# A change to a kernel

A Trainium2 kernel in raw Bass. Each change is traced through the code before it is run; then its result is given, and at the end why.

## The inputs

From the reference program:

~~~python
D_MODEL = 1024
BATCH = 1
SEQ = 256
DEPTH = 2
N_A_LAYERS = DEPTH // 2
N_B_LAYERS = DEPTH - N_A_LAYERS
EPS = 1e-6
PLE_DIM = 256
D_FF = ((8 * D_MODEL // 3 + 255) // 256) * 256
A_KEY_DIM = 128
A_HEADS = D_MODEL // A_KEY_DIM
A_VAL_DIM = D_MODEL // A_HEADS
A_WIDTH = A_HEADS * A_KEY_DIM
A_CHUNK = 64
B_HEADS = 16
B_NOPE = 128
B_ROPE = 64
B_VDIM = 128
B_Q_LORA = 512
B_KV_LORA = 256
Q_BLOCK = 128
ROPE_THETA = 10000.0
HEAD_DIM = 64
MOBA_HEADS = D_MODEL // (2 * HEAD_DIM)
NSA_HEADS = D_MODEL // (2 * HEAD_DIM)
NSA_KV_GROUPS = 2
NSA_HPG = NSA_HEADS // NSA_KV_GROUPS
MOBA_BLOCK = 256
MOBA_TOPK = 3
CMP_LEN = 32
CMP_STRIDE = 16
SLC_BLOCK = 64
SLC_TOPN = 16
WINDOW = 512
Q_CHUNK = 128
RMS_EPS = 1e-6
NEG = -1e9
FORCE_BONUS = 1e4
MOBA_W = MOBA_HEADS * HEAD_DIM
NSA_W = NSA_HEADS * HEAD_DIM
KV_W = NSA_KV_GROUPS * HEAD_DIM
SPLITS = [MOBA_W] * 4 + [NSA_W] + [KV_W] * 6 + [3 * NSA_HEADS] + [NSA_W]
D_IN = sum(SPLITS)
_drawn_inputs = setup_inputs
def setup_inputs(seed=0):
    out = dict(first_inputs(seed))
    for name, value in second_inputs(seed + 1).items():
        if name != "x":
            out[name + "_2"] = value
    return out
def setup_inputs(seed=0):
    import zlib
    import numpy as np
    out = dict(_drawn_inputs(seed))
    spreads = {}
    factors = {'a_out_gain': 4.461,
     'kv_norm_in': 8.0,
     'kv_latent_norm': 8.0,
     'b_q_norm': 8.0,
     'b_ada_2': 2.849,
     'pe_k_2': 8.0}
    for name, (base, spread) in spreads.items():
        noise = np.random.default_rng([zlib.crc32(name.encode()), seed]).standard_normal(out[name].shape)
        drawn = base * np.exp(spread * noise) if base else spread * noise
        out[name] = __import__('jax').numpy.asarray(drawn.astype(out[name].dtype))
    for name, factor in factors.items():
        out[name] = (out[name] * factor).astype(out[name].dtype)
    return out
~~~

## The kernel

This version passes the check below. Parts that the changes do not touch are left out, as marked.

~~~python
import numpy as np
import concourse.bass as bass
from concourse import mybir
F32 = mybir.dt.float32
F32R = mybir.dt.float32r
BF16 = mybir.dt.bfloat16
I32 = mybir.dt.int32
U32 = mybir.dt.uint32
ACT = mybir.ActivationFunctionType
ALU = mybir.AluOpType
AX = mybir.AxisListType
P = 128
# ... lines 13 to 15 left out
KD = D // P
# ... lines 17 to 25 left out
AHEAD = NSLOT - 1
# ... lines 27 to 37 left out
CMP_T = 15
# ... lines 39 to 75 left out
        self.at, self.count, self.last = at, {}, None
# ... lines 77 to 79 left out
        self.last = (sem, n)
# ... lines 81 to 85 left out
        self.last = (sem, self.count[sem.name])
def chunk_table():
    first, n = {}, 0
    sizes = []
    for f, after in ((0, [("hgrn", 16), ("aout", 4)]), (1, [("ple0", 5), ("kvd", 2)]),
                     (2, [("dq", 2), ("kvup", 4), ("uq", 8), ("bout", 8)]), (3, [("ple1", 5)])):
        sizes += [(f"in{f}", 2 * PAIRS), (f"out{f}", PAIRS)] + after
    for l in range(2):
        sizes += [(f"win{l}", 16), (f"wout{l}", 4)]
    for name, size in sizes:
        first[name] = n
        n += size
    return first, n
EPS2, GAIN_C = 52, 53
def build(nc, io, known):
    at = {}
    first, n_chunks = chunk_table()
# ... lines 103 to 106 left out
    for l in range(2):
        used[first[f"win{l}"] + 14], parts[first[f"win{l}"] + 14] = (KD * 24, 0), (1, 0)
        for n in (11, 15):
            parts[first[f"win{l}"] + n] = (2, 2)
# ... lines 111 to 119 left out
    act_steps, dve_steps, pool_steps = sem["act_steps"], sem["dve_steps"], sem["pool_steps"]
    gate_scaled, up_scaled, silu_ready = sem["gate_scaled"], sem["up_scaled"], sem["silu_ready"]
    hidden_ready, hidden_hi, hidden_lo = sem["hidden_ready"], sem["hidden_hi"], sem["hidden_lo"]
    def when(name):
        s, n = known[name] if known else ("pe_groups", 1)
        return sem[s], n
# ... lines 126 to 135 left out
    X = fixed("X", [P, KD, T])
    sq_at = base[0]
    sq = fixed("sq", [P, KD, T])
# ... lines 139 to 156 left out
    small = fixed("small", [P, 64])
# ... lines 158 to 204 left out
    hg_f = [hg_f0, sq]
# ... lines 206 to 219 left out
    sq_f = place("sq_f", [P, KD, T])
    xh2 = place("xh2", [P, KD, T], F32R)
# ... lines 222 to 279 left out
    win = place("win", [P, 2, 16, 2 * CMP_T])
# ... lines 281 to 304 left out
    def g_kv(k):
# ... lines 306 to 324 left out
    def half_columns(c, h):
        return slice(HC * h, HC * h + (used[c][h] or 8)) if c in used else slice(HC * h, HC * (h + 1))
# ... lines 327 to 333 left out
    for m in range(4):
        ITEMS += [("win", m, True, False), ("slc", m, False, True)]
# ... lines 336 to 338 left out
    def _(sp):
# ... lines 340 to 418 left out
        for l in range(2):
            w = io["w_in_2"][l]
            for n, (name, j) in enumerate(WIN):
                if name in ("kskw", "vsvw"):
                    c = first[f"win{l}"] + n
# ... lines 424 to 431 left out
                load(first[f"win{l}"] + n, (KD, width), w[:, OFF[name] + 256 * j:OFF[name] + 256 * j + width])
            load_cols(f"wout{l}", io["w_out_2"][l], 256, D)
        for h in range(2):
            for t in range(TB):
                cols = slice(D // 2 * h, D // 2 * (h + 1))
# ... lines 437 to 440 left out
    def _(pool):
        did = Steps(at)
        nc.gpsimd.memset(ones[:, :], 1.0).then_inc(*did(pool_steps))
        nc.gpsimd.memset(small[:, EPS2:EPS2 + 1], EPS * EPS).then_inc(*did(pool_steps))
# ... lines 445 to 490 left out
        def levels():
# ... lines 492 to 495 left out
            for n, L in enumerate(LEVELS):
                for half, hs in enumerate((slice(0, 4), slice(4, 8))):
# ... lines 498 to 507 left out
            for half, hs in enumerate((slice(0, 4), slice(4, 8))):
# ... lines 509 to 518 left out
        def fold(s):
            pool.wait_ge(*when(("sq", s, 3)))
            G.tensor_tensor(sq[:, 0:4, :], sq[:, 0:4, :], sq[:, 4:8, :], ALU.add).then_inc(*did(pool_steps))
            pool.wait_ge(*did.last)
            G.tensor_tensor(sq[:, 0:2, :], sq[:, 0:2, :], sq[:, 2:4, :], ALU.add).then_inc(*did(pool_steps, ("folded", s)))
# ... lines 524 to 539 left out
        for l in range(2):
            pool.wait_ge(*when(("x", 8 + 2 * l, 3)))
            for z in (kcz, ghr):
                last = nc.gpsimd.memset(z[tuple(slice(None) for _ in z.shape)], 0.0).then_inc(*did(pool_steps))
            nc.gpsimd.memset(small[:, 32:33], 0.0).then_inc(*did(pool_steps, ("zeros", l)))
# ... lines 545 to 550 left out
    def _(act):
        did = Steps(at)
        A = nc.scalar.activation
# ... lines 554 to 564 left out
        def hi(c, it=None, halves=(0, 1)):
            if c >= n_chunks:
                return
            i2 = 0 if it is None else 32 * it
            i4 = 0 if it is None else 4 * it
            for h in halves:
                act.wait_ge(landed[c % NRAW][h], 16 * landings[c][h] + i2)
                if c >= NSLOT and h == 0:
                    act.wait_ge(pe_groups, when(("chunk", c - NSLOT))[1] + i4)
                cols = half_columns(c, h)
                A(w_hi[:, c % NSLOT, cols], w_raw[:, c % NRAW, cols], ACT.Copy).then_inc(*did(hi_ready))
        def high(nu, v, gain, m, xh=xh):
            act.wait_ge(*when(("x", v, m)))
            for k in (2 * m, 2 * m + 1):
                A(xh[:, k, :], X[:, k, :], ACT.Copy, scale=gain(k)).then_inc(*did(act_steps, ("xh", nu, k)))
        def evict(m):
            act.wait_ge(*when(("xin", m)))
            A(X[:, 2 * m:2 * m + 2, :], two(bank[m][:, :]), ACT.Copy).then_inc(*did(act_steps, ("x", 0, m)))
        def norm(nu, v, gain, s, free, late=(), mid=None):
            act.wait_ge(*when(free))
            for m in range(4):
                if free == ("col", 0) and m == 1:
                    evict(1)
                    hi(0, None, [0])
                if free == ("col", 0) and m == 2:
                    evict(3)
                    hi(0, None, [1])
                high(nu, v, gain, m)
                if mid is not None and m == 1:
                    hi(mid)
            if free == ("col", 0):
                hi(1)
            if s is not None:
                if s > 0:
                    act.wait_ge(*when(("sums", s - 1)))
                for m in range(4):
                    A(sq[:, 2 * m:2 * m + 2, :], X[:, 2 * m:2 * m + 2, :], ACT.Square).then_inc(*did(act_steps, ("sq", s, m)))
            for c in late:
                hi(c)
        def root(s):
            act.wait_ge(*when(("sums", s)))
            if s > 0:
                act.wait_ge(*when(("rs", s - 1)))
            A(std[:, :], bank[sums_bank(s)][:, 0:T], ACT.Sqrt, bias=eps[:, :], scale=1.0 / D).then_inc(*did(act_steps, ("std", s)))
        def ffn(f, nu, v, gain, s, free, late=(), aside=None, before_out=None, summed=False, mid=None):
            norm(nu, v, gain, None if summed else s, free, late, mid)
            c = first[f"in{f}"]
            n0 = PAIRS * f
            def pair(c, p, it=None):
                o = 0 if it is None else 2 * it
                hi(c + NSLOT, it)
# ... lines 616 to 619 left out
                hi(c + 1 + NSLOT, it)
# ... lines 621 to 623 left out
            def first_pair():
                hi(c + AHEAD)
                if f:
                    hi(c + NSLOT)
                root(s)
                if f == 0:
                    hi(c + NSLOT)
                hi(c + 1 + NSLOT)
# ... lines 632 to 646 left out
            for q in range(9):
                hi(c + q + NSLOT)
# ... lines 649 to 659 left out
        def bounds(q):
            load_late(q)
            if q == 3:
                act.wait_ge(*when("lb_shift"))
                A(small[:, 16:32], small[:, 0:16], ACT.Exp).then_inc(*did(act_steps, "lb_exp"))
        act.wait_ge(*when("memsets"))
        ffn(0, 0, 0, g_norm(0, 0), 0, ("col", 0), range(2, AHEAD), aside, bounds)
        c0 = first["hgrn"]
        norm(1, 1, g_norm(0, 1), 1, ("chunk", first["out0"] - 1), [c0 - 1 + AHEAD])
        for j in range(4):
            if j != 1:
                hi(c0 + j + AHEAD)
            if j == 0:
                hi(c0 + 1 + AHEAD)
                root(1)
# ... lines 675 to 680 left out
        for j in range(4):
            hi(c0 + 4 + j + AHEAD)
            for h in (2 * j, 2 * j + 1):
                A(hg_a[:, h, :], hg_a[:, h, :], ACT.Ln, bias=lb[:, h:h + 1], scale=oml[:, h:h + 1]).then_inc(*did(act_steps, ("ln", h)))
        def level_exp(n):
            for half, hs in enumerate((slice(0, 4), slice(4, 8))):
                act.wait_ge(*when(("diff", n, half)))
                if n >= 2:
                    act.wait_ge(*when((("lev", n - 2), half)))
                elif n == 1 and half == 0:
                    act.wait_ge(*when(("sums", 1)))
                A(hg_f[n % 2][:, hs, :], hg_a[:, hs, :], ACT.Exp).then_inc(*did(act_steps, ("exp", n, half)))
        level_exp(0)
        for n in range(8):
            if n < 7:
                level_exp(n + 1)
            hi(c0 + 8 + n + AHEAD)
        act.wait_ge(*when(("g", 2)))
        A(hg_g[:, 0:6, :], hg_g[:, 0:6, :], ACT.Sigmoid).then_inc(*did(act_steps, ("gate_sg", 0)))
        for m in range(4):
            act.wait_ge(*when(("o", m)))
            A(sq[:, 2 * m:2 * m + 2, :], two(bank[4 + m][:, :]), ACT.Square).then_inc(*did(act_steps, ("osq", m)))
        for m in range(4):
            act.wait_ge(*when(("osum", m)))
            A(hg_a[:, 2 * m:2 * m + 2, :], two(bank[m][:, :]), ACT.Ln, bias=eps[:, :], scale=1.0 / P).then_inc(*did(act_steps, ("oln", m)))
        for m in range(4):
            act.wait_ge(*when(("oln", m)))
            A(hg_a[:, 2 * m:2 * m + 2, :], hg_a[:, 2 * m:2 * m + 2, :], ACT.Exp, scale=-0.5).then_inc(*did(act_steps, ("ors", m)))
        for m in range(4):
            if m == 3:
                act.wait_ge(*when(("g", 3)))
                A(hg_g[:, 6:8, :], hg_g[:, 6:8, :], ACT.Sigmoid).then_inc(*did(act_steps, ("gate_sg", 3)))
            act.wait_ge(*when(("og", m)))
            A(hg_oh[:, 2 * m:2 * m + 2, :], hg_b[:, 2 * m:2 * m + 2, :], ACT.Copy).then_inc(*did(act_steps, ("oh", m)))
        for j in range(3):
            hi(first["aout"] + j + AHEAD)
        def embedding(l, q):
            if q == 1:
                act.wait_ge(*when(("pt", l)))
                A(pth[:, :, :], pt[:, :, :], ACT.Copy).then_inc(*did(act_steps, ("pth", l)))
            elif l == 0:
                rope_tables()
        ffn(1, 3, 2, g_norm(0, 2), 2, ("chunk", first["hgrn"] + 15), [first["in1"] - 1 + AHEAD], None, lambda q: embedding(0, q))
# ... lines 724 to 756 stand in the diff
        for m in range(4):
            A(sq[:, 2 * m:2 * m + 2, :], X[:, 2 * m:2 * m + 2, :], ACT.Square).then_inc(*did(act_steps, ("sq", 4, m)))
        def latent_squares():
            act.wait_ge(*when("ck"))
            A(sq[:, 0:2, :], ck[:, :, :], ACT.Square).then_inc(*did(act_steps, "cksq"))
        def latent_split(q):
            if q == 1:
                act.wait_ge(*when("cksum"))
                A(std[:, :], bank[2][:, 0:T], ACT.Sqrt, bias=eps[:, :], scale=1.0 / 256).then_inc(*did(act_steps, "ckstd"))
            else:
                act.wait_ge(*when("ckn"))
                A(ckh[:, :, :], ck[:, :, :], ACT.Copy).then_inc(*did(act_steps, "ckh"))
        ffn(2, 6, 4, g_norm(1, 0), 4, ("chunk", first["kvd"] - 1), [first["kvd"] + 1 + AHEAD], latent_squares, latent_split, True, first["kvd"] + AHEAD)
        norm(7, 5, g_norm(1, 1), 5, ("chunk", first["out2"] - 1), [first["dq"] - 1 + AHEAD])
        c0 = first["dq"]
        for j in range(2):
            if j == 0:
                hi(c0 + AHEAD)
                hi(c0 + 1 + AHEAD)
                root(5)
            act.wait_ge(*when(("cq", j)))
            A(sq[:, 2 * j:2 * j + 2, :], cq[:, 2 * j:2 * j + 2, :], ACT.Square).then_inc(*did(act_steps, ("cqsq", j)))
        for u in range(4):
            hi(first["kvup"] + u + AHEAD)
            for b in range(TB):
                act.wait_ge(*when(("v", u, b)))
                A(vb[:, b, 512 * u:512 * u + 512], bank[4 * (u % 2) + 2 + b][:, :], ACT.Copy).then_inc(*did(act_steps, ("vb", u, b)))
            if u == 0:
                act.wait_ge(*when("cqsum"))
                A(std2[:, :], bank[4][:, 0:T], ACT.Sqrt, bias=eps[:, :], scale=1.0 / 512).then_inc(*did(act_steps, "cqstd"))
            if u == 1:
                for j in range(4):
                    act.wait_ge(*when(("cqn", j)))
                    A(cqh[:, j, :], cq[:, j, :], ACT.Copy).then_inc(*did(act_steps, ("cqh", j)))
        for u in range(8 - AHEAD):
            hi(first["uq"] + u + AHEAD)
        def exps(item, b0, s, nm, den):
            act.wait_ge(*when(("max", item)))
            i = item[-1]
            if i >= 3:
                act.wait_ge(*when(("pt", item[:-1] + (i - 3,))))
            for h in range(2):
                for t in range(TB):
                    n = (t + 1) * P
                    if item[0] == "c":
                        src = bank[b0 + h][:, t * P:t * P + n]
                    else:
                        src = bank[b0 + t][:, h * n:(h + 1) * n]
                    A(s[:, h, t * P:t * P + n], src, ACT.Exp, bias=nm[:, 2 * t + h:2 * t + h + 1],
                      accum_out=den[:, 2 * t + h:2 * t + h + 1]).then_inc(*did(act_steps, ("exps", item)))
        def probs_t(item, buf):
            act.wait_ge(*when(("pt", item)))
            A(buf[:, :, :], twin[2][:, :, 0:3 * P], ACT.Copy).then_inc(*did(act_steps, ("ptcopy", item)))
        for i in range(8):
            exps(("b", i), 2 * (i % 2), sB[:, i % 3], nmB[:, i % 3], denB[:, i % 3])
            if i >= 1:
                probs_t(("b", i - 1), ptB[:, (i - 1) % 2])
            if i >= 2:
                act.wait_ge(*when(("ob", i - 2)))
                A(oh[:, 2 * (i - 2):2 * (i - 2) + 2, :], two(bank[6 + i % 2][:, :]), ACT.Copy).then_inc(*did(act_steps, ("oh", "b", i - 2)))
            hi(first["bout"] + i // 2, None, [i % 2])
        probs_t(("b", 7), ptB[:, 1])
        for i in (6, 7):
            act.wait_ge(*when(("ob", i)))
            A(oh[:, 2 * i:2 * i + 2, :], two(bank[6 + i % 2][:, :]), ACT.Copy).then_inc(*did(act_steps, ("oh", "b", i)))
        for j in range(1, 7):
            hi(first["bout"] + j + AHEAD)
        ffn(3, 8, 6, g_norm(1, 2), 6, ("chunk", first["dq"] + 1), [first["in3"] - 1 + AHEAD], None, lambda q: embedding(1, q))
        ple(1, 9, 7, 7)
        def squares(v, s):
            for m in range(4):
                act.wait_ge(*when(("x", v, m)))
                if m == 0:
                    act.wait_ge(*when(("sums", s - 1)))
                A(sq[:, 2 * m:2 * m + 2, :], X[:, 2 * m:2 * m + 2, :], ACT.Square).then_inc(*did(act_steps, ("sq", s, m)))
            root(s)
# ... lines 833 to 838 stand in the diff
                squares(v, s)
                hi(first["win1"] + 1)
            for k in range(KD):
                act.wait_ge(*when(("xn", l, k)))
                A(xh[:, k, :], sq[:, k, :], ACT.Identity, bias=mods[:, l, k:k + 1]).then_inc(*did(act_steps, ("xh", nu, k)))
            c0 = first[f"win{l}"]
# ... lines 845 to 852 stand in the diff
            for n, (name, j) in enumerate(WIN):
                if n < 15:
                    hi(c0 + n + AHEAD)
                if name == "gl":
                    act.wait_ge(*when(("hid", l)))
                    A(gh[:, 0:60], bank[3][0:DH, 0:60], ACT.Gelu_apprx_tanh).then_inc(*did(act_steps, ("gelu", l)))
                if name in ("zm", "zn"):
                    act.wait_ge(*when(("win", l, n)))
                    z = zm if name == "zm" else zn
                    A(z[:, 2 * j:2 * j + 2, :], two(bank[n % 8][:, :]), ACT.Silu).then_inc(*did(act_steps, ("z", l, n)))
                if name == "gl":
                    act.wait_ge(*when(("win", l, n)))
                    A(gates_f[:, :], bank[n % 8][0:24, 0:T], ACT.Sigmoid).then_inc(*did(act_steps, ("gates_f", l)))
            act.wait_ge(*when(("gates_t", l)))
            A(gates[:, :, :], two(bank[5][:, 0:64])[:, :, 0:24], ACT.Copy).then_inc(*did(act_steps, ("gates", l)))
            def tail(i):
                item = ("c", l, i)
                if ITEMS[i][0] != "cmp":
                    return probs_t(item, ptC[:, i % 2])
                act.wait_ge(*when(("pt", item)))
                A(ptK[:, :], bank[4][:, 0:T], ACT.Copy).then_inc(*did(act_steps, ("ptcopy", item)))
            def y_hi(i):
                kind, m, start, stop = ITEMS[i]
                if stop:
                    k = m if kind == "moba" else 4 + m
                    act.wait_ge(*when(("y", l, k)))
                    A(xh[:, k, :], yC[:, k % 2, :], ACT.Copy).then_inc(*did(act_steps, ("yh", l, k)))
            for i, (kind, m, start, stop) in enumerate(ITEMS):
                if kind == "cmp":
                    act.wait_ge(*when(("max", ("c", l, i))))
                    A(sC[:, i % 3, 0, 0:T], sC[:, i % 3, 0, 0:T], ACT.Exp).then_inc(*did(act_steps, ("exps", ("c", l, i))))
                else:
                    exps(("c", l, i), 2 * (i % 2), sC[:, i % 3], nmC[:, i % 3], denC[:, i % 3])
                if i == 1:
                    hi(first[f"wout{l}"] + 2)
                elif 2 <= i < 4:
                    hi(first[f"wout{l}"] + 3, None, [i - 2])
# ... lines 890 to 896 left out
            A(small[:, EPS2 - 1:EPS2], small[:, EPS2:EPS2 + 1], ACT.Sqrt).then_inc(*did(act_steps))
            s += 1
            for j in range(4):
                act.wait_ge(*when(("wout", l, j)))
                A(sq[:, 2 * j:2 * j + 2, :], two(bank[j][:, :]), ACT.Square).then_inc(*did(act_steps, ("sq", s, j)))
            if l == 0:
                root(s)
                hi(first[f"wout{l}"] + 4)
        act.wait_ge(*when("sumsT"))
        A(stdT[:, :], bank[4][:, 0:TB], ACT.Sqrt, bias=eps[:, :], scale=1.0 / D).then_inc(*did(act_steps, "stdT"))
    @block.tensor
    def _(pe):
        did = Steps(at)
# ... lines 910 to 927 left out
        def sums(s):
# ... lines 929 to 931 left out
            for k in range(tiles):
                pe.wait_ge(*when(("folded", s) if s in FOLDED else ("sq", s, k // 2)))
                last = mm(bank[b][:, 0:T], ones[:, :], sq[:, k, :], start=(k == 0), stop=(k == tiles - 1))
            last.then_inc(*did(pe_groups, ("sums", s)))
            release[b] = ("std", s)
        def sums_pair(s, m, sq=sq):
# ... lines 938 to 940 left out
            pe.wait_ge(*when(("sq", s, m)))
            for k in (2 * m, 2 * m + 1):
                last = mm(bank[b][:, 0:T], ones[:, :], sq[:, k, :], start=(k == 0), stop=(k == KD - 1))
# ... lines 944 to 989 left out
        def xwait(nu):
            return lambda k: ("xl", nu, k)
        def ffn(f, nu, s, aside=None, before_out=None):
# ... lines 993 to 996 left out
            def half(c, b, waits, it=None):
                w = split(c, (KD, 256))
                if waits and f == 0:
                    return as_they_come(b, w, xwait(nu), xs, c)
                pe.wait_ge(lo_ready, 2 * (c + 1) + (0 if it is None else 8 * it))
                if waits:
                    return as_they_come(b, w, xwait(nu))
# ... lines 1004 to 1090 left out
        c0 = first["hgrn"]
        for j in range(4):
            columns(c0 + j, 4 + j, xs, xwait(1) if j == 0 else None, ("pf", j), steady=j == 2)
# ... lines 1094 to 1096 left out
        for j in range(4):
            columns(c0 + 4 + j, 4 + j, xs, None, ("pq", j))
# ... lines 1099 to 1129 left out
        for n in range(7):
            c, j = c0 + 8 + n, n % 4
            if n < 4:
                tokens(c, 4 + j, xs, ("pi", j), slice(0, 256))
# ... lines 1134 to 1160 left out
        for m in range(4):
            take(m)
            pe.wait_ge(*when(("osq", m)))
            mm(bank[m][:, :], ones[:, :], sq[:, 2 * m:2 * m + 2, :].rearrange("p a n -> p (a n)"), start=True, stop=True).then_inc(*did(pe_groups, ("osum", m)))
            release[m] = ("oln", m)
        columns(c0 + 15, 0, xs, None, ("pg", 3))
# ... lines 1167 to 1179 left out
        def ple(l, nu, v, s):
# ... lines 1181 to 1193 left out
            for j in range(4):
                columns(c + 1 + j, 4 + j, xs, xwait(nu) if j == 0 else None, ("pgate", l, j))
# ... lines 1196 to 1202 left out
        xs2 = (xh2, xl2)
# ... lines 1204 to 1213 left out
        def latent_sums():
            take(2)
            pe.wait_ge(*when("cksq"))
            for k in range(2):
                last = mm(bank[2][:, 0:T], ones[:, :], sq[:, k, :], start=(k == 0), stop=(k == 1))
# ... lines 1219 to 1232 left out
        for u in range(4):
# ... lines 1234 to 1253 left out
            if u == 0:
                take(4)
                for k in range(4):
                    pe.wait_ge(*when(("cqsq", k // 2)))
                    last = mm(bank[4][:, 0:T], ones[:, :], sq[:, k, :], start=(k == 0), stop=(k == 3))
# ... lines 1259 to 1325 left out
        c0 = first["bout"]
        def bout(q):
# ... lines 1328 to 1330 left out
            pe.wait_ge(lo_ready, 2 * (c0 + q + 1))
            pe.wait_ge(*when(("ol", "b", q)))
            w = split(c0 + q, (2, D))
# ... lines 1334 to 1339 left out
            if q < 7:
                last.then_inc(*did(pe_groups, ("chunk", c0 + q)))
# ... lines 1342 to 1357 left out
        at[("chunk", c0 + 7)] = at[("bout", 3)]
# ... lines 1359 to 1364 left out
        for m in range(4):
            sums_pair(9, m, sq_f)
        def token_sums(m):
            if m == 0:
                take(4)
            pe.wait_ge(*when(("sq", 12, m)))
            for k in (2 * m, 2 * m + 1):
                for t in range(TB):
                    last = mm(bank[4][:, t:t + 1], sq[:, k, t * P:(t + 1) * P], ones[:, 0:1],
# ... lines 1374 to 1386 left out
        for l in range(2):
            nu, v, s = 10 + 2 * l, 9 + l, 9 + 2 * l
            if l:
                sums(s)
                for m in range(4):
                    take(4 + m)
                    pe.wait_ge(*when(("x", 10, m)))
                    for t in range(TB):
                        for k in (2 * m, 2 * m + 1):
                            last = nc.tensor.transpose(bank[4 + m][:, t * T + k % 2 * P:t * T + k % 2 * P + P], X[:, k, t * P:(t + 1) * P], ident)
                    last.then_inc(*did(pe_groups, ("xt", m)))
                    release[4 + m] = ("xT", m)
            c0 = first[f"win{l}"]
            def project(n, name, j):
                c, b = c0 + n, n % 8
                key = ("win", l, n)
                if name in ("qm", "km", "qn", "zm", "zn"):
                    columns(c, b, xs, xwait(nu) if n == 0 else None, key)
                    release[b] = ("z", l, n) if name[0] == "z" else ("proj", l, n)
                elif name in ("vm", "vsvw"):
                    tokens(c, b, xs, key, slice(0, 256))
# ... lines 1408 to 1427 left out
            def compress_hidden():
                take(3)
                pe.wait_ge(sem["cmp_landed"], 80 * (l + 1))
                for kv in range(2):
                    pe.wait_ge(*when(("windows", l, kv)))
                    for r in range(16):
                        last = mm(bank[3][0:DH, 30 * kv:30 * kv + 30], wc1[:, kv, r, :], win[:, kv, r, :], start=(r == 0), stop=(r == 15))
# ... lines 1435 to 1452 left out
            def scores_c(i):
# ... lines 1454 to 1470 left out
                keys = {"moba": km[:, m], "slc": ksd[:, g], "win": kwd[:, g]}[kind]
                for h in range(2):
                    take(b0 + h)
                for t in range(TB):
                    for h in range(2):
                        rows_ = slice(h * DH, (h + 1) * DH)
# ... lines 1477 to 1495 left out
            def values_c(i):
# ... lines 1497 to 1505 left out
                if (kind, m) == ("win", 0):
                    pe.wait_ge(*when(("proj", l, 15)))
                    pe.wait_ge(*when(("vcz", l)))
                for t in range(TB):
                    for h in range(2):
                        v = {"moba": vmt[:, t, 2 * m + h, :], "slc": vst[:, t, g, :], "win": vwt[:, t, g, :]}[kind]
                        rows_, cols = slice(h * DH, (h + 1) * DH), slice(t * P, T)
                        last = mm(bank[b][rows_, cols], v, ptC[:, i % 2, h, t * T:T + t * P], start=(start and t == 0), stop=(kind == "moba" and t == 1), skip_group_check=True)
                if kind == "slc":
                    rows_ = slice(32 * m, 32 * m + 32)
# ... lines 1516 to 1578 left out
    def _(dve):
        did = Steps(at)
        V = nc.vector
        def lo(c, it=None, halves=(0, 1)):
            if c >= n_chunks:
                return
            for h in halves:
                dve.wait_ge(hi_ready, 2 * c + h + 1 + (0 if it is None else 8 * it))
                cols = half_columns(c, h)
                V.tensor_tensor(w_lo[:, c % NSLOT, cols], w_raw[:, c % NRAW, cols], f32(w_hi[:, c % NSLOT, cols]), ALU.subtract).then_inc(*did(lo_ready))
        def low(nu, gain, m, xh=xh, xl=xl):
            for k in (2 * m, 2 * m + 1):
                dve.wait_ge(*when(("xh", nu, k)))
                V.scalar_tensor_tensor(xl[:, k, :], X[:, k, :], gain(k), f32(xh[:, k, :]), ALU.mult, ALU.subtract).then_inc(*did(dve_steps, ("xl", nu, k)))
        def norm(nu, gain, late=(), add=None):
            if add is not None:
                add(0)
            for m in range(4):
                if add is not None and m < 3:
                    add(m + 1)
                low(nu, gain, m)
            for c in late:
                lo(c)
        def add_ffn(f, v):
            def add(m):
                dve.wait_ge(*when(("ffn_out", f, m)))
                V.scalar_tensor_tensor(X[:, 2 * m:2 * m + 2, :], two(bank[4 + m][:, :]), 0.5, X[:, 2 * m:2 * m + 2, :], ALU.mult, ALU.add).then_inc(*did(dve_steps, ("x", v, m)))
# ... lines 1606 to 1611 left out
        def modulation(f, b=2):
            dve.wait_ge(*when(("modsum", f)))
            n = slice(2 * MOD * f, 2 * MOD * (f + 1))
# ... lines 1615 to 1626 left out
        def ffn(f, nu, v, gain, s, late=(), aside=None, before_out=None, add=None):
            if add is not None:
                add()
            else:
                norm(nu, gain, late)
# ... lines 1632 to 1698 left out
        V.memset(small[:, 50:51], 0.0).then_inc(*did(gate_scaled))
        V.memset(small[:, 51:52], 0.0).then_inc(*did(up_scaled))
        dve.wait_ge(*when(("cols", 0)))
        V.tensor_copy(col0[:, 0:103], bank[4][:, 0:103]).then_inc(*did(dve_steps, ("col", 0)))
        def evict(m):
            dve.wait_ge(*when(("xin", m)))
            V.tensor_copy(X[:, 2 * m:2 * m + 2, :], two(bank[m][:, :])).then_inc(*did(dve_steps, ("x", 0, m)))
# ... lines 1706 to 1723 left out
        def bounds(q):
            if q == 1:
                V.tensor_max(small[:, 32:40], col0[:, 64:72], col0[:, 72:80]).then_inc(*did(dve_steps))
                dve.wait_ge(*did.last)
                V.tensor_tensor(two(small[:, 0:16]), two(col0[:, 64:80]), rep(small[:, 32:40], 2), ALU.subtract).then_inc(*did(dve_steps, "lb_shift"))
                return
            dve.wait_ge(*when("lb_exp"))
            V.tensor_tensor(small[:, 32:40], small[:, 16:24], small[:, 24:32], ALU.add).then_inc(*did(dve_steps))
            dve.wait_ge(*did.last)
            V.reciprocal(small[:, 40:48], small[:, 32:40]).then_inc(*did(dve_steps))
            dve.wait_ge(*did.last)
            V.tensor_tensor(lb[:, :], small[:, 16:24], small[:, 40:48], ALU.mult).then_inc(*did(dve_steps))
# ... lines 1736 to 1741 left out
        c0 = first["hgrn"]
        norm(1, g_norm(0, 1), [c0 - 1 + AHEAD], add_ffn(0, 1))
        for j in range(4):
            if j != 1:
                lo(c0 + j + AHEAD)
            if j == 0:
                lo(c0 + 1 + AHEAD)
# ... lines 1749 to 1751 left out
        for j in range(4):
# ... lines 1753 to 1757 left out
            if j < 3:
                lo(c0 + 4 + j + AHEAD)
# ... lines 1760 to 1763 left out
        lo(c0 + 7 + AHEAD)
# ... lines 1765 to 1770 left out
        def factors(n, only=(0, 1)):
            L = LEVELS[n] if n < 7 else P
            for half in only:
                hs = slice(4 * half, 4 * half + 4)
# ... lines 1775 to 1785 left out
        def merge(n, only=None):
# ... lines 1787 to 1796 left out
        for n in range(5):
            factors(n + 1)
            if n < 4:
                lo(c0 + 8 + n + AHEAD)
# ... lines 1801 to 1811 left out
        lo(c0 + 12 + AHEAD)
        lo(c0 + 13 + AHEAD)
# ... lines 1814 to 1818 left out
        lo(c0 + 14 + AHEAD)
        lo(c0 + 15 + AHEAD)
        dve.wait_ge(*when(("gate_sg", 0)))
        for m in range(3):
            pair_ = slice(2 * m, 2 * m + 2)
            dve.wait_ge(*when(("osq", m)))
            V.scalar_tensor_tensor(hg_b[:, pair_, :], two(bank[4 + m][:, :]), out_gain, hg_g[:, pair_, :], ALU.mult, ALU.mult).then_inc(*did(dve_steps, ("og1", m)))
        def out_lo(m):
            pair_ = slice(2 * m, 2 * m + 2)
            dve.wait_ge(*when(("oh", m)))
            V.tensor_tensor(hg_ol[:, pair_, :], hg_b[:, pair_, :], f32(hg_oh[:, pair_, :]), ALU.subtract).then_inc(*did(dve_steps, ("ol", m)))
        for m in range(3):
            pair_ = slice(2 * m, 2 * m + 2)
            dve.wait_ge(*when(("ors", m)))
            dve.wait_ge(*when(("og1", m)))
            V.tensor_tensor(hg_b[:, pair_, :], hg_b[:, pair_, :], hg_a[:, pair_, :], ALU.mult).then_inc(*did(dve_steps, ("og", m)))
# ... lines 1835 to 1843 left out
        def add_aout(j):
            dve.wait_ge(*when(("aout", j)))
            V.tensor_tensor(X[:, 2 * j:2 * j + 2, :], X[:, 2 * j:2 * j + 2, :], two(bank[4 + j][:, :]), ALU.add).then_inc(*did(dve_steps, ("x", 2, j)))
# ... lines 1847 to 1850 left out
            for m in range(3):
                low(3, g_norm(0, 2), m)
            add_aout(3)
            low(3, g_norm(0, 2), 3)
            lo(first["in1"] - 1 + AHEAD)
        def embedding(l, q):
            if q == 1:
                dve.wait_ge(*when(("ptin", l)))
                V.tensor_copy(pt[:, :, :], two(bank[2][:, :])).then_inc(*did(dve_steps, ("pt", l)))
            else:
                dve.wait_ge(*when(("pth", l)))
                V.tensor_tensor(ptl[:, :, :], pt[:, :, :], f32(pth[:, :, :]), ALU.subtract).then_inc(*did(dve_steps, ("ptl", l)))
        ffn(1, 3, 2, g_norm(0, 2), 2, (), angles, lambda q: embedding(0, q), after_aout)
        def ple(l, nu, v, s):
            c = first[f"ple{l}"]
            norm(nu, g_norm(l, 3), [c - 1 + AHEAD, c + AHEAD], add_ffn(2 * l + 1, v))
            for m in range(4):
                dve.wait_ge(*when(("pp", l, m)))
                V.tensor_copy(pp[:, 2 * m:2 * m + 2, :], two(bank[m][:, :])).then_inc(*did(dve_steps, ("ppc", l, m)))
            def finish(j):
                pair_ = slice(2 * j, 2 * j + 2)
                dve.wait_ge(*when(("pgs", l, j)))
                V.tensor_tensor(pg[:, pair_, :], pg[:, pair_, :], pp[:, pair_, :], ALU.mult).then_inc(*did(dve_steps))
                dve.wait_ge(*did.last)
                V.tensor_tensor(X[:, pair_, :], X[:, pair_, :], pg[:, pair_, :], ALU.add).then_inc(*did(dve_steps, ("x", v + 1, j)))
            def normed(j):
                dve.wait_ge(*when(("pgate", l, j)))
                V.tensor_tensor(pg[:, 2 * j:2 * j + 2, :], two(bank[4 + j][:, :]), rep(rs[:, :], 2), ALU.mult).then_inc(*did(dve_steps, ("pg", l, j)))
            lo(c + 1 + AHEAD)
            lo(c + 2 + AHEAD)
            inv(s)
            if l == 1:
                normed(0)
                normed(1)
                finish(0)
                normed(2)
                finish(1)
# ... lines 1888 to 1894 stand in the diff
                    lo(c + 1 + j + AHEAD)
                    modulation(1)
                normed(j)
                if j >= 1:
                    low(5, g_kv, j - 1, xh2, xl2)
                finish(j)
            low(5, g_kv, 3, xh2, xl2)
            lo(c + 4 + AHEAD)
        ple(0, 4, 3, 3)
        def latent():
            dve.wait_ge(*when("kd0"))
            V.tensor_tensor(ck[:, :, :], two(bank[4][:, :]), rep(rs[:, :], 2), ALU.mult).then_inc(*did(dve_steps, "ck"))
            dve.wait_ge(*when(("chunk", first["kvd"] + 1)))
            V.tensor_tensor(kr[:, :], bank[5][:, 0:T], rs[:, :], ALU.mult).then_inc(*did(dve_steps, "kr"))
            dve.wait_ge(*did.last)
            dve.wait_ge(*when("rope"))
            V.tensor_tensor(kr_t[:, 0, :], kr[:, :], cos[:, :], ALU.mult).then_inc(*did(dve_steps))
        def latent_split(q):
            if q == 3:
                dve.wait_ge(*when("ckh"))
                V.tensor_tensor(ckl[:, :, :], ck[:, :, :], f32(ckh[:, :, :]), ALU.subtract).then_inc(*did(dve_steps, "ckl"))
                return
            dve.wait_ge(*when("ckstd"))
            V.reciprocal(rs2_kv[:, :], std[:, :]).then_inc(*did(dve_steps))
            dve.wait_ge(*did.last)
            for k in range(2):
                V.scalar_tensor_tensor(ck[:, k, :], ck[:, k, :], g_latent(k), rs2_kv[:, :], ALU.mult, ALU.mult).then_inc(*did(dve_steps, "ckn"))
            dve.wait_ge(*when("krswap"))
            V.tensor_tensor(kr_t[:, 1, :], bank[3][:, 0:T], sin[:, :], ALU.mult).then_inc(*did(dve_steps, "kr_sin"))
            dve.wait_ge(*did.last)
            for h in range(2):
                rows_ = slice(h * ROPE, (h + 1) * ROPE)
                V.tensor_tensor(krz[rows_, h, :], kr_t[rows_, 0, :], kr_t[rows_, 1, :], ALU.add).then_inc(*did(dve_steps))
        def third_norm():
            for m in range(4):
                low(6, g_norm(1, 0), m)
                if m == 1:
# ... lines 1932 to 1977 left out
        def maxima(item, b0, nm):
            for t in range(TB):
                dve.wait_ge(*when(("s", item, t)))
                V.tensor_reduce(nm[:, 2 * t:2 * t + 2], two(bank[b0 + t][:, 0:2 * (t + 1) * P]), AX.X, ALU.max, negate=True).then_inc(*did(dve_steps, ("max", item)))
        def maxima_b(i):
            maxima(("b", i), 2 * (i % 2), nmB[:, i % 3])
        def weigh(item, s, den, rd):
            dve.wait_ge(*when(("exps", item)))
            dve.wait_ge(*did.last)
            V.reciprocal(rd[:, :], den[:, :]).then_inc(*did(dve_steps))
            dve.wait_ge(*did.last)
            scale(item, s, rd)
        def scale(item, s, rd):
            for h in range(2):
                for t in range(TB):
                    cols = slice(0, P) if t == 0 else slice(P, 3 * P)
                    V.tensor_scalar(s[:, h, cols], s[:, h, cols], rd[:, 2 * t + h:2 * t + h + 1], None, ALU.mult).then_inc(*did(dve_steps, ("probs", item)))
        def out_b(i):
            dve.wait_ge(*when(("oh", "b", i)))
            V.tensor_tensor(ol[:, 2 * i:2 * i + 2, :], two(bank[6 + i % 2][:, :]), f32(oh[:, 2 * i:2 * i + 2, :]), ALU.subtract).then_inc(*did(dve_steps, ("ol", "b", i)))
        maxima_b(0)
        maxima_b(1)
        for i in range(8):
            weigh(("b", i), sB[:, i % 3], denB[:, i % 3], rdB[:, i % 3])
            if i >= 2:
                out_b(i - 2)
            if i < 6:
                maxima_b(i + 2)
            lo(first["bout"] + i // 2, None, [i % 2])
        for i in (6, 7):
            out_b(i)
        for j in range(1, 7):
            lo(first["bout"] + j + AHEAD)
        def add_bout(m):
            dve.wait_ge(*when(("bout", m)))
            V.tensor_tensor(X[:, 2 * m:2 * m + 2, :], X[:, 2 * m:2 * m + 2, :], two(bank[m][:, :]), ALU.add).then_inc(*did(dve_steps, ("x", 6, m)))
        ffn(3, 8, 6, g_norm(1, 2), 6, (), None, lambda q: embedding(1, q), lambda: norm(8, g_norm(1, 2), [first["in3"] - 1 + AHEAD], add_bout))
        V.tensor_tensor(small[:, GAIN_C:GAIN_C + KD], col0[:, 95:95 + KD], col0[:, 95:95 + KD], ALU.mult).then_inc(*did(dve_steps))
        dve.wait_ge(*did.last)
# ... lines 2017 to 2023 stand in the diff
                dve.wait_ge(*did.last)
                V.tensor_tensor(gpre[:, :], gpre[:, :], col0[:, 95:95 + KD], ALU.mult).then_inc(*did(dve_steps))
            inv(s if l else 8)
            dve.wait_ge(*when(("sums", s if l else 8)))
            def scaled(k):
                V.scalar_tensor_tensor(sq[:, k, :], X[:, k, :], gpre[:, k:k + 1], rs[:, :], ALU.mult, ALU.mult).then_inc(*did(dve_steps, ("xn", l, k)))
            scaled(0)
            scaled(1)
            for k in range(KD):
                if k + 2 < KD:
# ... lines 2034 to 2044 stand in the diff
                return float(2.0 ** (-8.0 * (h + 1) / HEADS_C))
            for h in range(HEADS_C):
                V.scalar_tensor_tensor(bias[:, h, :], const[:, C_DIST:C_DIST + T], -slope(h), const[:, C_DMASK:C_DMASK + T], ALU.mult, ALU.add).then_inc(*did(dve_steps))
                V.scalar_tensor_tensor(cbias[:, :, h, 0:CMP_T], two(const[:, C_CMPD:C_CMPD + 2 * CMP_T]), -slope(h),
                                       two(const[:, C_CMPM:C_CMPM + 2 * CMP_T]), ALU.mult, ALU.add).then_inc(*did(dve_steps))
            V.memset(cbias[:, :, :, CMP_T:16], NEG).then_inc(*did(dve_steps))
            c0 = first[f"win{l}"]
            for n, (name, j) in enumerate(WIN[:15]):
                lo(c0 + n + AHEAD)
                if l == 0 and n == 3:
                    modulation(3, 1)
                    dve.wait_ge(*when(("std", 9)))
                    V.reciprocal(sin[:, :], cos[:, :]).then_inc(*did(dve_steps, ("rs", 9)))
                    dve.wait_ge(*did.last)
                if l == 0 and 4 <= n < 4 + KD:
                    V.scalar_tensor_tensor(X[:, n - 4, :], X[:, n - 4, :], g_final(n - 4), sin[:, :], ALU.mult, ALU.mult).then_inc(*did(dve_steps, ("x", 9, (n - 4) // 2)))
                b = n % 8
                key, done = ("win", l, n), ("proj", l, n)
                src = two(bank[b][:, :])
                if name in ("qm", "qn"):
                    dve.wait_ge(*when(key))
                    q = qm if name == "qm" else qs
                    V.tensor_scalar(q[:, 2 * j:2 * j + 2, :], src, float(DH ** -0.5), None, ALU.mult).then_inc(*did(dve_steps, done))
                elif name == "km":
                    dve.wait_ge(*when(key))
                    V.tensor_copy(km[:, 2 * j:2 * j + 2, :], src).then_inc(*did(dve_steps, done))
                elif name == "vm":
                    dve.wait_ge(*when(key))
                    V.tensor_copy(vmt[:, :, 4 * j:4 * j + 4, :], src.rearrange("p t (h d) -> p t h d", d=DH)).then_inc(*did(dve_steps, done))
                elif name == "kcvc":
                    dve.wait_ge(*when(key))
                    V.tensor_copy(kA[:, 0:2, :], src).then_inc(*did(dve_steps, ("kA", l, 0)))
                    at[done] = at[("kA", l, 0)]
                elif name == "kskw":
                    dve.wait_ge(*when(key))
                    V.tensor_copy(kA[:, 2:4, :], src).then_inc(*did(dve_steps, ("kA", l, 1)))
                    at[done] = at[("kA", l, 1)]
                if name == "kskw":
                    dve.wait_ge(*when(("kB", l, 0)))
                    kB = two(bank[0][:, :])
                    for g, low, high in ((0, kA[:, 0:2, :], kB), (1, kB, kA[:, 0:2, :])):
                        V.tensor_copy(kc2[0:DH, :, g, :], low[0:DH, :, :]).then_inc(*did(dve_steps))
                        V.tensor_copy(kc2[DH:P, :, g, 0:T - 1], high[DH:P, :, 1:T]).then_inc(*did(dve_steps, ("kB_used", l, 0)))
                    dve.wait_ge(*did.last)
                    for kv in range(2):
                        pe_col = col2[:, 32 * kv + 16 * l:32 * kv + 16 * l + 16]
                        for g in range(GROUPS):
                            for a in range(2):
                                toks = kc2[:, kv, g, 16 * a:16 * a + 240].rearrange("p (t r two) -> p t r two", r=8, two=2)[:, :, :, 0]
                                dst = win[:, kv, 8 * a:8 * a + 8, CMP_T * g:CMP_T * (g + 1)].rearrange("p r t -> p t r")
                                V.tensor_tensor(dst, toks, rep(pe_col[:, 8 * a:8 * a + 8], CMP_T), ALU.add).then_inc(*did(dve_steps, ("windows", l, kv)))
                if (name, j) == ("zn", 0):
                    dve.wait_ge(*when(("kB", l, 1)))
                    for which, kd in ((0, ksd), (1, kwd)):
                        here, there = kA[:, 2 + which, :], bank[1][:, which * T:(which + 1) * T]
                        for g in range(GROUPS):
                            for h in range(2):
                                rows_ = slice(h * DH, (h + 1) * DH)
# ... lines 2103 to 2108 left out
            for h in range(2):
                rows_ = slice(h * DH, (h + 1) * DH)
# ... lines 2111 to 2114 left out
            def maxima_c(i):
# ... lines 2116 to 2118 left out
                if ITEMS[i][0] != "cmp":
                    for t in range(TB):
                        V.tensor_reduce(nm[:, 2 * t:2 * t + 2], twin[i % 2][:, :, t * P:t * P + (t + 1) * P], AX.X, ALU.max, negate=True).then_inc(*did(dve_steps, ("max", item)))
# ... lines 2122 to 2124 left out
                V.tensor_reduce(nm16, rows16, AX.X, ALU.max, negate=True).then_inc(*did(dve_steps))
                dve.wait_ge(*did.last)
                V.tensor_tensor(s_[:, 0, 0:T].rearrange("p (a n) -> p a n", n=16), rows16, nm16.unsqueeze(2).to_broadcast([P, 16, 16]), ALU.add).then_inc(*did(dve_steps, ("max", item)))
            def weigh_c(i):
# ... lines 2129 to 2133 left out
                if kind == "cmp":
                    s16 = s_[:, 0, 0:T].rearrange("p (a n) -> p a n", n=16)
                    V.tensor_reduce(nmK[:, :, :].rearrange("p t h -> p (t h)"), s16, AX.X, ALU.add).then_inc(*did(dve_steps))
# ... lines 2137 to 2146 left out
                if kind != "moba":
                    dve.wait_ge(*did.last)
                    branch = {"slc": 1, "win": 2}[kind]
# ... lines 2150 to 2172 left out
            key, done, src = ("win", l, 15), ("proj", l, 15), two(bank[7][:, :])
# ... lines 2174 to 2192 left out
            for j in range(4):
                dve.wait_ge(*when(("sq", s + 1, j)))
                for k in (2 * j, 2 * j + 1):
                    V.tensor_scalar(y2[:, k, :], bank[j][:, k % 2 * T:(k % 2 + 1) * T], gpost[:, k:k + 1], None, ALU.mult).then_inc(*did(dve_steps, ("y2", l, j)))
            if l == 0:
                inv(s + 1)
                def normed(j):
                    pair_ = slice(2 * j, 2 * j + 2)
                    V.tensor_tensor(y2[:, pair_, :], y2[:, pair_, :], rep(rs[:, :], 2), ALU.mult).then_inc(*did(dve_steps, ("yn", j)))
                normed(0)
                for j in range(4):
                    if j < 3:
                        normed(j + 1)
                    pair_ = slice(2 * j, 2 * j + 2)
                    dve.wait_ge(*when(("yn", j)))
                    V.tensor_tensor(X[:, pair_, :], X[:, pair_, :], y2[:, pair_, :], ALU.add).then_inc(*did(dve_steps, ("x", 10, j)))
# ... lines 2209 to 2213 left out
        for h in range(2):
            for t in range(TB):
                cols = slice(D // 2 * h, D // 2 * (h + 1))
# ... lines 2217 to 2244 left out
~~~

## The check

Each version is built for the chip and then run in the instruction-level simulator with its race detector on. The run must end, and the outputs must be finite and agree with the reference within bounds. A version can fail by a data race, a semaphore race, a deadlock, NaN or inf, wrong values, a read of memory that it has not written, or a refusal by the build. The simulator fills memory that was never written with NaN and refuses most reads of bytes that still belong to an earlier tile.

## Change 1, to the kernel above

~~~diff
--- before.py
+++ after.py
@@ -724,33 +724,41 @@
         def ple(l, nu, v, s):
             c = first[f"ple{l}"]
             norm(nu, v, g_norm(l, 3), s, ("chunk", first[f"out{2 * l + 1}"] - 1), [c - 1 + AHEAD, c + AHEAD])
-            for j in range(4):
-                if j in (0, 2):
-                    hi(c + 1 + j + AHEAD)
-                if j == 0:
-                    hi(c + 2 + AHEAD)
-                    root(s)
-                    if l == 1:
-                        act.wait_ge(*when("gain_c"))
-                        A(small[:, GAIN_C:GAIN_C + KD], small[:, GAIN_C:GAIN_C + KD], ACT.Sqrt).then_inc(*did(act_steps, "gain_r"))
-                if l == 0 and j >= 1:
-                    high(5, 4, g_kv, j - 1, xh2)
+            hi(c + 1 + AHEAD)
+            hi(c + 2 + AHEAD)
+            root(s)
+            def sigmoid(j):
                 act.wait_ge(*when(("pg", l, j)))
                 A(pg[:, 2 * j:2 * j + 2, :], pg[:, 2 * j:2 * j + 2, :], ACT.Sigmoid).then_inc(*did(act_steps, ("pgs", l, j)))
-                if l == 1 and j >= 1:
-                    last_squares(j - 1)
-            if l == 0:
-                high(5, 4, g_kv, 3, xh2)
-            else:
+            if l == 1:
+                act.wait_ge(*when("gain_c"))
+                A(small[:, GAIN_C:GAIN_C + KD], small[:, GAIN_C:GAIN_C + KD], ACT.Sqrt).then_inc(*did(act_steps, "gain_r"))
+                act.wait_ge(*did.last)
+                for j in range(3):
+                    sigmoid(j)
+                last_squares(0)
+                plain_squares(0)
+                last_squares(1)
+                plain_squares(1)
+                sigmoid(3)
+                last_squares(2)
+                last_squares(3)
                 A(small[:, EPS2 - 1:EPS2], small[:, EPS2:EPS2 + 1], ACT.Sqrt).then_inc(*did(act_steps))
-                last_squares(3)
+                return
+            for j in range(4):
+                if j == 2:
+                    hi(c + 1 + j + AHEAD)
+                if j >= 1:
+                    high(5, 4, g_kv, j - 1, xh2)
+                sigmoid(j)
+            high(5, 4, g_kv, 3, xh2)
             hi(c + 4 + AHEAD)
         def last_squares(m):
-            pair_ = slice(2 * m, 2 * m + 2)
             act.wait_ge(*when(("x", 8, m)))
-            act.wait_ge(*when("gain_r"))
             for k in (2 * m, 2 * m + 1):
                 A(sq[:, k, :], X[:, k, :], ACT.Square, scale=small[:, GAIN_C + k:GAIN_C + k + 1]).then_inc(*did(act_steps, ("sq", 8, m)))
+        def plain_squares(m):
+            pair_ = slice(2 * m, 2 * m + 2)
             A(sq_f[:, pair_, :], X[:, pair_, :], ACT.Square).then_inc(*did(act_steps, ("sq", 9, m)))
         ple(0, 4, 3, 3)
         act.wait_ge(*when(("sums", 3)))
@@ -833,6 +841,7 @@
         act.wait_ge(*when(("sums", 8)))
         act.wait_ge(*when(("rs", 7)))
         A(std[:, :], bank[sums_bank(8)][:, 0:T], ACT.Sqrt, bias=small[:, EPS2:EPS2 + 1], scale=1.0 / D).then_inc(*did(act_steps, ("std", 8)))
+        hi(first["win0"] + 1)
         for l in range(2):
             nu, v, s = 10 + 2 * l, 9 + l, 9 + 2 * l
             if l:
@@ -845,8 +854,8 @@
             if l == 0:
                 act.wait_ge(*when(("sums", 9)))
                 A(cos[:, :], bank[sums_bank(9)][:, 0:T], ACT.Sqrt, bias=eps[:, :], scale=1.0 / D).then_inc(*did(act_steps, ("std", 9)))
+            hi(c0 + 2)
             if l:
-                hi(c0 + 2)
                 for m in range(4):
                     act.wait_ge(*when(("xt", m)))
                     A(xT[:, :, T * m:T * m + T], two(bank[4 + m][:, :]), ACT.Copy).then_inc(*did(act_steps, ("xT", m)))
@@ -1888,7 +1897,9 @@
                 finish(2)
                 normed(3)
                 finish(3)
-                lo(c + 3 + AHEAD)
+                for m in (2, 3):
+                    pair_ = slice(2 * m, 2 * m + 2)
+                    V.tensor_tensor(sq_f[:, pair_, :], X[:, pair_, :], X[:, pair_, :], ALU.mult).then_inc(*did(dve_steps, ("sq", 9, m)))
                 return
             for j in range(4):
                 if j == 2:
@@ -2017,7 +2028,7 @@
         V.tensor_scalar(small[:, GAIN_C:GAIN_C + KD], small[:, GAIN_C:GAIN_C + KD], EPS, None, ALU.add).then_inc(*did(dve_steps, "gain_c"))
         ple(1, 9, 7, 7)
         for l in range(2):
-            nu, v, s = 10 + 2 * l, 9 + l, 9 + 2 * l
+            nu, v, s, c0 = 10 + 2 * l, 9 + l, 9 + 2 * l, first[f"win{l}"]
             V.scalar_tensor_tensor(gpre[:, :], mods[:, l, 8:16], 1.0, col1[:, 48 + 8 * l:56 + 8 * l], ALU.add, ALU.mult).then_inc(*did(dve_steps))
             V.tensor_tensor(gpost[:, :], mods[:, l, 16:24], col1[:, 64 + 8 * l:72 + 8 * l], ALU.mult).then_inc(*did(dve_steps))
             if l == 0:
@@ -2034,11 +2045,8 @@
                     scaled(k + 2)
                 dve.wait_ge(*when(("xh", nu, k)))
                 V.scalar_tensor_tensor(xl[:, k, :], sq[:, k, :], mods[:, l, k:k + 1], f32(xh[:, k, :]), ALU.add, ALU.subtract).then_inc(*did(dve_steps, ("xl", nu, k)))
-            if l == 0:
-                lo(first["win0"] + 2)
-            if l:
-                lo(first["win1"] + 1)
-                lo(first["win1"] + 2)
+            lo(c0 + 1)
+            lo(c0 + 2)
             dve.wait_ge(*did.last)
             dve.wait_ge(*when(("zeros", l)))
             def slope(h):
~~~

### Trace

1. The hunks in order.
- ACT `ple`: `hi(c+1+AHEAD)`, `hi(c+2+AHEAD)` and `root(s)` move ahead of the loop. For l=1 there is a new sequence of sigmoids and squares, then `return`, so `hi(c+3+AHEAD)` and `hi(c+4+AHEAD)` are not issued there.
- ACT `last_squares` is split. The `sq_f` half becomes `plain_squares`, called only for m=0,1. The `gain_r` wait becomes one `act.wait_ge(*did.last)`.
- ACT after std 8: a new `hi(first["win0"] + 1)`.
- ACT layer loop: `hi(c0 + 2)` runs for both l.
- DVE `ple`, l=1: `lo(c+3+AHEAD)` goes. Two `V.tensor_tensor` squares of X pairs 2 and 3 into `sq_f` are added, with key `("sq", 9, m)` on `dve_steps`.
- DVE layer loop: `c0` is bound early, and `lo(c0+1)`, `lo(c0+2)` run for both l.

2. Chunk order on ACT. Does the `hi` sequence still visit every chunk once and in order? `ple1` has 5 chunks and `win0` follows, so c+5 = win0. The running code gives `hi(first[f"wout{l}"] + 4)`, which is win1+0, then win1+1, c0+2, and n=0 gives c0+AHEAD. That fits AHEAD=3 and NSLOT=4. For l=1 the old calls were c+2, c+3, c+4, win0+0, win0+1, win0+2. The new ones are c+2 and c+3 in `norm`, c+4 and win0+0 at the top, win0+1 after std 8, and win0+2 after std 9. The order is unchanged. For l=0 the calls c+1, c+2, c+3, c+4 (+AHEAD) remain, with c+3 at j=2. Closed.

3. Chunk order on DVE. The old order had `lo(c+3+AHEAD)` = win0+1 inside `ple`, then win0+2 after the `xl` loop. The new one issues win0+1 and win0+2 after the `xl` loop, and l=1 is as before. `lo` waits for `hi_ready` at 2*c+h+1, which the in-order `hi` sequence supplies. Closed.

4. Can the later `hi`/`lo` form a cycle? ACT issues win0+1 after `("sums", 8)` and `("rs", 7)`, and needs PE chunk win0-3 = ple1+2 released. PE's gate columns use chunks ple1+1..ple1+4, and `lo` for ple1+4 is `lo(c+1+AHEAD)`, still before `inv(s)`. DVE's `lo(win0+1)` follows the eight `xl` operations, whose `xh` ACT issues after `hi(win0+1)`. `hi(win0+2)` follows `("sums", 9)`, which needs the squares. PE needs `lo` of win0+1 only in its layer loop. The printed lines show no cycle.

5. The l=1 hand-off between ACT and DVE. DVE runs normed 0, normed 1, finish 0, normed 2, finish 1, finish 2, normed 3, finish 3. ACT runs sigmoid 0, 1, 2, squares 0, squares 1, sigmoid 3, squares 2 and 3.
- Sigmoid 2 needs `("pg", 1, 2)`, issued after finish 0, which needs only `("pgs", 1, 0)`.
- Squares 1 need `("x", 8, 1)` from finish 1, which needs pgs 1.
- Sigmoid 3 needs normed 3, behind finish 2, which needs pgs 2; that was issued earlier on ACT.

No deadlock. `gain_c` is produced on DVE before `ple(1, ...)`.

6. ACT operands. `last_squares` reads `small[:, GAIN_C...]` as its scale. The Sqrt that writes it is followed by `act.wait_ge(*did.last)`, so that same-engine read is ordered. `plain_squares(0)` and `plain_squares(1)` follow `last_squares` of the same m, whose `act.wait_ge(*when(("x", 8, m)))` covers X. `sq` itself is free, because `root(s)` waits for `("sums", 7)`. Closed.

7. The PE consumer. `sums_pair(9, m, sq_f)` waits on `when(("sq", s, m))`. `when` returns the semaphore recorded for the key, so pairs 0 and 1 wait on `act_steps` and pairs 2 and 3 on `dve_steps`. All four pairs of `sq_f` are written under that name before being read. The new operands are fp32 SBUF tensors on VectorE, which are legal. What else occupies `sq_f`'s bytes is set by left-out lines.

8. The new DVE reads of X. `finish(j)` is:
`V.tensor_tensor(pg..., ALU.mult)`, `dve.wait_ge(*did.last)`, `V.tensor_tensor(X[:, pair_, :], X[:, pair_, :], pg[:, pair_, :], ALU.add).then_inc(*did(dve_steps, ("x", v + 1, j)))`.
No wait follows the add. Is the X pair complete when the new square reads it?
- m=2: X pair 2 (k=4,5) is written by finish 2. Then finish 3 multiplies and waits for `did.last`. If finish 2's add is count N on `dve_steps`, normed 3 is N+1 and the multiplication N+2. The wait for N+2 cannot pass until the add has incremented. Ordered.
- m=3: X pair 3 (k=6,7) is written by finish 3's add, count N+3. The square for m=2 is N+4, with no wait in front. The square for m=3 then reads `X[:, 6:8, :]`, again with no wait. The last wait on the DVE queue is for N+2, below the add's N+3.

9. Can queue order alone close the m=3 case? The Trainium skill's VectorE page says the drain between operations does not make a same-engine read-after-write safe without a semaphore. It also reports that one intervening DVE operation removed the staleness measured on the chip, and the m=2 square is such an operation. That is an observation about timing; it supplies no semaphore edge from the add to the read, and the check includes a race detector.

The kernel's own form agrees. In the residual update, `normed(j + 1)` stands between the producer and the reader of `y2`, yet `dve.wait_ge(*when(("yn", j)))` is still there. On ACT, `evict(m)` is followed by a wait for `("x", 0, m)` even with `hi` between. Here nothing plays that part: ACT's wait on `("x", 8, 3)` orders ACT's read, not DVE's. The suspicion stands.

10. Correction to a possible reading of step 7: PE's wait for `("sq", 9, 3)` orders PE after the square. It says nothing of whether the square saw finish 3's result, so it does not repair step 8.

11. Later X writes. The final scaling of X in the win loop waits for `("std", 9)`, which follows `("sums", 9)` and so all four squares. Write-after-read on X is ordered.

12. Weighing. Chunk order, semaphore counts, keys and the hand-offs close. One unordered pair remains: VectorE's write of X pair 3 in `finish(3)` and VectorE's read of the same bytes for `sq_f` pair 3. It is present on every schedule, since the queue is fixed and carries no wait between them. The outputs might still come out right, but the expected first failure is a data race on X reported by the detector. The remaining doubt is whether the detector accepts same-engine order when one operation lies between.

Verdict before the run: it fails with a data race (chance of passing: 14 in 100).

### Result

The version failed with a data race.

~~~text
RaceCondition: Single-core race (core 0)
READ(X_52) without proper synchronization with prior op WRITE(X_52) which is DVE instruction #1074, but this READ is only synchronized with DVE instructions through #1073.
Prior Instruction I-14531 : DVE TensorTensor wait:S[dve_steps]>=393 out=[dt.float32@X_52_set+1536:[[2048, 128], [1, 512]]] in=[dt.float32@X_52_set+1536:[[2048, 128], [1, 512]], dt.float32@pg_113_set+1536:[[2048, 128], [1, 512]]] op=AluOpType.add  update:S[dve_steps]++1
Current Instruction I-14533 : DVE TensorTensor out=[dt.float32@sq_f_114_set+1536:[[2048, 128], [1, 512]]] in=[dt.float32@X_52_set+1536:[[2048, 128], [1, 512]], dt.float32@X_52_set+1536:[[2048, 128], [1, 512]]] op=AluOpType.mult  update:S[dve_steps]++1
~~~

## Trying a fix

Step 8 found it. The prior `TensorTensor` add, DVE #1074, is `finish(3)` writing X+1536, pair 3; its own wait is `dve_steps` >= 393. The current multiply into sq_f+1536 is synchronized only through #1073. A `did.last` wait directly after `finish(3)` supplies the missing edge.

~~~diff
--- before.py
+++ after.py
@@ -1898,4 +1898,5 @@
                 normed(3)
                 finish(3)
+                dve.wait_ge(*did.last)
                 for m in (2, 3):
                     pair_ = slice(2 * m, 2 * m + 2)
~~~

At the new line `did.last` is the add of `finish(3)`, so both squares see finished X pairs, and the increment waited for is already queued: no cycle and no changed count. The remaining risk is a fault hidden behind the first stop: another user of the bytes of `sq_f`, whose placement is left out, or the moved `hi` and `lo` calls. The chunk order and hand-offs closed in the trace, so passing is likely. Chance of passing: 87 in 100.

The patched version passed the check.

The run confirms that the race is gone and that nothing behind it fails in the simulator; the patched version was not run on a chip. The patch cures the fault with a true completion edge and keeps every part of the change. Placed ahead of the loop, it also holds the pair 2 square until `finish(3)`'s add is done, although only the pair 3 square needed the new wait.

## Why change 1 failed

The rule that decides the case is the detector's: same-engine queue order on VectorE is not synchronization, and a wait orders a read only if it cannot pass before the write has completed, as a wait that reaches the write's own count cannot. Before the change, ScalarE squared all four pairs into `sq_f` behind `act.wait_ge(*when(("x", 8, m)))`, so a semaphore stood between each add and its square.

The one intervening DVE operation that the Trainium skill's VectorE page reports as removing the measured staleness is here the m=2 square. On a chip this spacing would likely read correct data, though that is an observation on other shapes and was not run here.

The trace in hindsight. The forecast before the run was right, and step 8 decided it. Its count of N+2 for the last wait and N+3 for the add is the gap that the message shows, and it cleared the m=2 square correctly.

The chunk arithmetic of steps 2 to 4 recounts correctly: with AHEAD=3, `hi(c + 3 + AHEAD)` is win0+1.

The doubt left in step 12, whether one operation in between satisfies the detector, is settled: it does not. Step 7 left the other tenants of `sq_f`'s bytes to unprinted lines; the patched version's run meets no further fault in the simulator.

To carry over. When squares or other reads move onto the VectorE queue that produces their input, find a wait that can pass only after the last write itself has completed, such as one that reaches its count or a later count of the same engine. A wait for an operation before it, or another instruction in between, does not satisfy the race detector.
